# A change to a kernel

A Trainium2 kernel in Tile for eight cores. Each change is traced through the code before it is run; then its result is given, and at the end why.

## The inputs

From the reference program:

~~~python
D_MODEL = 1024
BATCH = 1
SEQ = 512
DEPTH = 2
N_A_LAYERS = DEPTH // 2
N_B_LAYERS = DEPTH - N_A_LAYERS
SSM_EXPAND = 2
D_INNER = SSM_EXPAND * D_MODEL
SSM_HEAD_DIM = 64
SSM_HEADS = D_INNER // SSM_HEAD_DIM
SSM_GROUPS = 4
SSM_HEADS_PER_GROUP = SSM_HEADS // SSM_GROUPS
SSM_STATE = 128
SSM_CONV = 4
SSM_CHUNK = 128
SSM_CONV_DIM = D_INNER + 2 * SSM_GROUPS * SSM_STATE
SSM_IN_DIM = D_INNER + SSM_CONV_DIM + SSM_HEADS
ATT_HEAD_DIM = 64
ATT_HEADS = D_MODEL // (2 * ATT_HEAD_DIM)
ATT_V_DIM = 2 * ATT_HEAD_DIM
ATT_BLOCK = 128
K_DIM = ATT_HEADS * 2 * ATT_HEAD_DIM
V_TOTAL = ATT_HEADS * ATT_V_DIM
NUM_BUCKETS = 32
MAX_DISTANCE = 128
FFN_DIM = 256 * ((8 * D_MODEL // 3 + 255) // 256)
FFN_CONV = 3
EPS = 1e-6
kernel_name = 'yoco_mamba2_diffattn_convffn'
~~~

The reference program's inputs, by name, type and shape, before any split over the cores:

~~~text
x: bfloat16 [1, 512, 1024]
ssm_ln_g: bfloat16 [1, 1024]
ssm_in_w: bfloat16 [1, 1024, 5152]
ssm_conv_w: bfloat16 [1, 4, 3072]
ssm_conv_b: bfloat16 [1, 3072]
ssm_dt_bias: bfloat16 [1, 32]
ssm_a_log: bfloat16 [1, 32]
ssm_d: bfloat16 [1, 32]
ssm_norm_g: bfloat16 [1, 2048]
ssm_out_w: bfloat16 [1, 2048, 1024]
kv_ln_g: bfloat16 [1024]
kv_w: bfloat16 [1024, 2048]
k_norm_g: bfloat16 [64]
rel_bias: bfloat16 [32, 8]
attn_ln_g: bfloat16 [1, 1024]
q_w: bfloat16 [1, 1024, 1024]
q_norm_g: bfloat16 [1, 64]
lam_vecs: bfloat16 [1, 4, 64]
subln_g: bfloat16 [1, 128]
attn_out_w: bfloat16 [1, 1024, 1024]
ffn_ln_g: bfloat16 [2, 1024]
ffn_up_w: bfloat16 [2, 1024, 5632]
ffn_conv_w: bfloat16 [2, 3, 5632]
ffn_conv_b: bfloat16 [2, 5632]
ffn_down_w: bfloat16 [2, 2816, 1024]
~~~

## The kernel

This version passes the check below.

~~~python
import math
import numpy as np
import concourse.bass as bass
import concourse.tile as tile
from concourse import mybir
BF = mybir.dt.bfloat16
H = mybir.dt.float16
F32 = mybir.dt.float32
I32 = mybir.dt.int32
A = mybir.ActivationFunctionType
M = mybir.AluOpType
X = mybir.AxisListType.X
C8 = ("core_a", "core_b", "hbm")
GROUPS = [list(range(8))]
EPS = 1e-6
LAM_INIT = 0.8 - 0.6 * math.exp(-0.3)
MAGIC = float(0x5F3759DF)
NEG = -30000.0
NCH = 2
TC = 512 // NCH
TS = TC // 8
NB = TC // 128
FT = [(0, 128), (128, 128), (256, 96)]
def input_shard_spec():
    return {
        "ssm_out_w": (None, C8, None),
        "ssm_norm_g": (None, C8),
        "ssm_dt_bias": (None, C8),
        "ssm_a_log": (None, C8),
        "ssm_d": (None, C8),
        "rel_bias": (None, C8),
        "q_w": (None, None, C8),
        "attn_out_w": (None, C8, None),
        "ffn_down_w": (None, C8, None),
    }
def _bucket(dist):
    n = np.maximum(dist, 0)
    nf = np.maximum(n, 1).astype(np.float32)
    large = 16 + (np.log(nf / np.float32(16)) / np.float32(math.log(8.0)) * np.float32(16)).astype(np.int32)
    return np.where(n < 16, n, np.minimum(large, 31))
def _constants():
    i = np.arange(128)
    ident = np.eye(128, dtype=np.float16)
    triu = (i[:, None] <= i[None, :]).astype(np.float16)
    maskgt = (i[:, None] > i[None, :]).astype(np.float16)
    ones = np.ones((128, 128), np.float16)
    blk = (i[:, None] // 64 == i[None, :] // 64).astype(np.float16)
    c16 = np.concatenate([ident, triu, maskgt, ones, blk], axis=1)
    m = np.arange(384)
    dist = 255 - m
    oh = np.zeros((32, 384), np.float16)
    oh[_bucket(dist), m] += 1
    oh[31, :] -= 1
    oh[:, dist < 0] = 0
    rowmask = np.where(dist < 0, NEG, 0.0).astype(np.float16)
    pad = np.zeros((128, 768), np.float16)
    pad[:32, :384] = oh
    pad[:, 384:] = rowmask[None]
    return np.concatenate([c16, pad], axis=1)
def kernel(tc: tile.TileContext, ins: dict, outs: list) -> None:
    nc = tc.nc
    V, S, P, T = nc.vector, nc.scalar, nc.gpsimd, nc.tensor
    E = mybir.EngineType
    out = outs[0]
    pid = nc.sync.partition_id()
    cdram = nc.inline_tensor(_constants(), name="kconst")
    with tc.sbuf_pool(name="wt", bufs=1) as wp, tc.sbuf_pool(name="wk", bufs=2) as kp, tc.psum_pool(
        name="ps", bufs=1
    ) as pp, tc.tile_pool(name="dr", bufs=1, space=bass.MemoryType.DRAM) as dp, tc.manual_schedule(
        engines={E.PE, E.DVE, E.Activation, E.SP}
    ):
        def mm(name):
            return pp.tile([128, 512], F32, name=name, tag="mm", bufs=4)
        def sx(name, shape=(128, 512), dtype=F32):
            return pp.tile(list(shape), dtype, name=name, tag="sx", bufs=4)
        def bc(ap, shape):
            return ap.to_broadcast(shape)
        def wload(dst, src):
            nc.sync.dma_start(out=dst, in_=src.rearrange("(k p) c -> p k c", p=128))
        xt = wp.tile([NCH * TS, 1024], BF, name="xt")
        nc.sync.dma_start(
            out=xt[:], in_=ins["x"][0].rearrange("(c r t) d -> r c t d", c=NCH, r=8)[bass.ds(pid, 1)].rearrange(
                "o c t d -> (o c) t d"
            )
        )
        kc = wp.tile([128, 1408], H, name="kc")
        nc.scalar.dma_start(out=kc[:, 0:640], in_=cdram[:, 0:640])
        ident, triu, maskgt, ones, blk = (kc[:, j * 128:(j + 1) * 128] for j in range(5))
        onehot, rowmask = kc[0:32, 640:1024], kc[:, 1024:1408]
        g0t = wp.tile([8, 128], BF, name="g0t")
        nc.scalar.dma_start(out=g0t[:], in_=ins["ssm_ln_g"][0].rearrange("(k p) -> k p", p=128))
        win = wp.tile([128, 8, 772], BF, name="win")
        gpo = (pid // 2) * 128
        ssm_in = ins["ssm_in_w"][0]
        pr = wp.tile([128, 704], BF, name="pr")
        V.memset(pr[:], 0.0)
        epst = wp.tile([128, 1], F32, name="epst")
        V.memset(epst[:], EPS)
        cw, cb = ins["ssm_conv_w"][0], ins["ssm_conv_b"]
        bv = wp.tile([128, 12], BF, name="bv")
        for j, nm in enumerate(("ssm_dt_bias", "ssm_a_log", "ssm_d")):
            P.dma_start(out=bv[:, 4 * j:4 * j + 4], in_=ins[nm][0:1, :].to_broadcast([128, 4]))
        wload(win[:, :, 768:772], ssm_in[:, bass.ds(pid * 4 + 5120, 4)])
        wload(win[:, :, 512:640], ssm_in[:, bass.ds(gpo + 4096, 128)])
        for q, n, src in ((0, 4, cw), (4, 1, cb)):
            nc.sync.dma_start(
                out=pr[q:q + n, 352:608].rearrange("k (h c) -> k h c", h=2),
                in_=src[:, 2048:3072].rearrange("k (h c) -> k h c", h=2)[:, :, bass.ds(gpo, 128)],
            )
            nc.sync.dma_start(out=pr[q:q + n, 0:256], in_=src[:, bass.ds(pid * 256, 256)])
        wload(win[:, :, 640:768], ssm_in[:, bass.ds(gpo + 4608, 128)])
        wload(win[:, :, 256:512], ssm_in[:, bass.ds(pid * 256 + 2048, 256)])
        gt = wp.tile([37, 128], BF, name="gt")
        def grow(r0, n, src):
            nc.sync.dma_start(out=gt[r0:r0 + n, :], in_=src)
        gate_n = [0]
        def gate(ap):
            gate_n[0] += 1
            t = wp.tile([1, 16], H, name=f"gate{gate_n[0]}")
            nc.sync.dma_start(out=t[:], in_=ap)
        wup, wdn = [None, None], [None, None]
        def load_ffn(l):
            u = wp.tile([128, 8, 704], BF, name=f"wup{l}")
            for h in range(2):
                wload(u[:, :, 352 * h:352 * h + 352], ins["ffn_up_w"][l][:, bass.ds(pid * 352 + 2816 * h, 352)])
            d = wp.tile([128, 3, 1024], BF, name=f"wdn{l}")
            dw = ins["ffn_down_w"][l]
            nc.sync.dma_start(out=d[:, 0:2, :], in_=dw[0:256, :].rearrange("(k p) c -> p k c", p=128))
            nc.sync.dma_start(out=d[0:96, 2, :], in_=dw[256:352, :])
            wup[l] = u
            wdn[l] = d
        wout = wp.tile([128, 2, 1024], BF, name="wout")
        wqkvh = wp.tile([128, 8, 384], H, name="wqkvh")
        wouth = wp.tile([128, 2, 1024], H, name="wouth")
        wo = wp.tile([128, 1024], BF, name="wo")
        lv = wp.tile([128, 4, 64], BF, name="lv")
        rb = wp.tile([32, 1], BF, name="rb")
        idb = wp.tile([128, 128], BF, name="idb")
        V.tensor_copy(idb[:], ident)
        S.preload_act_table_set("natural_log_exp_and_others")
        spare = []
        def fill(n=1):
            for _ in range(min(n, len(spare))):
                spare.pop(0)()
        pend = []
        def flush():
            while pend:
                pend.pop(0)()
        def table(name):
            S.preload_act_table_set(name)
        LNEXP, SILU = "natural_log_exp_and_others", "silu_and_others"
        def rsqrt(v, shape, name):
            y = kp.tile(shape, F32, name=name + "y")
            a = kp.tile(shape, F32, name=name + "a")
            V.tensor_scalar(y[:].bitcast(I32), v.bitcast(I32), -0.5, MAGIC, M.mult, M.add)
            for _ in range(2):
                V.tensor_tensor(a[:], y[:], y[:], M.mult)
                V.scalar_tensor_tensor(a[:], a[:], -0.5, v, M.mult, M.mult)
                V.scalar_tensor_tensor(y[:], a[:], 1.5, y[:], M.add, M.mult)
                flush()
            return y
        def rsqrt_act(v, shape, name, dtype=F32, **kw):
            y = kp.tile(shape, F32, name=name + "l", bufs=1)
            S.activation(y[:], v, A.Ln, **kw)
            z = kp.tile(shape, dtype, name=name + "e", bufs=1)
            S.activation(z[:], y[:], A.Exp, scale=-0.5)
            return z
        g0p = sx("g0p", (128, 8), BF)
        T.transpose(g0p[:], g0t[:], idb[0:8, 0:8])
        g0 = wp.tile([128, 8], F32, name="g0")
        V.tensor_copy(g0[:], g0p[:])
        xp = sx("xp", (128, 8, NCH * TS), BF)
        for k in range(8):
            T.transpose(xp[:, k, :], xt[:, k * 128:(k + 1) * 128], idb[0:NCH * TS, 0:NCH * TS])
        xres = [wp.tile([128, 8, TS], F32, name=f"xres{c}") for c in range(NCH)]
        xalls = [None] * NCH
        xgs = [None] * NCH
        sqs = [None] * NCH
        def norm1(c, gain):
            xr = xres[c]
            sq = kp.tile([128, 8, TS], BF, name="sq")
            S.activation(sq[:], xr[:], A.Square)
            xg = xr
            if gain is not None:
                xg = kp.tile([128, 8, TS], F32, name="xg")
                V.tensor_tensor(xg[:], xr[:], bc(gain.unsqueeze(2), [128, 8, TS]), M.mult)
            sqs[c], xgs[c] = sq, xg
        def norm2(c, act=False):
            sq, xg = sqs[c], xgs[c]
            ss = sx("ss")
            for k in range(8):
                T.matmul(ss[:, :TS], ones, sq[:, k, :], start=k == 0, stop=k == 7)
            if act:
                r = rsqrt_act(ss[:, :TS], [128, TS], "nr", bias=epst[:], scale=1.0 / 1024)
            else:
                v = kp.tile([128, TS], F32, name="nv")
                V.tensor_scalar(v[:], ss[:, :TS], 1.0 / 1024, EPS, M.mult, M.add)
                r = rsqrt(v[:], [128, TS], "nr")
            xh = kp.tile([128, 8, TS], H, name="xh")
            V.tensor_tensor(xh[:], xg[:], bc(r[:].unsqueeze(1), [128, 8, TS]), M.mult)
            xall = kp.tile([128, 8, 8, TS], H, name="xall")
            with tc.collective(replica_groups=GROUPS, shared_outs=[xall[:]], sems=1, stream=c) as cc:
                inc = cc.remote_dma_broadcast_einops(
                    xall[:].rearrange("p r k t -> p r (k t)"),
                    xh[:].rearrange("p k t -> p (k t)"),
                    remote_sem=cc.sems[0],
                    repeat="R p f -> S p R f",
                )
                cc.wait_inc(cc.sems[0], inc, acquire=[xall[:]])
            xalls[c] = xall
        recs = [None] * NCH
        def exchange(c, snd, width, dtype):
            rec = kp.tile([128, 8, width], dtype, name="rec", tag="rec")
            with tc.collective(replica_groups=GROUPS, shared_outs=[rec[:]], sems=1, stream=c) as cc:
                inc = cc.remote_dma_broadcast_einops(
                    rec[:], snd[:], remote_sem=cc.sems[0], rearrange="R p S f -> S p R f"
                )
                cc.wait_inc(cc.sems[0], inc, acquire=[rec[:]])
            recs[c] = rec
        def project(snd, lhs, rhs):
            n = len(rhs)
            def part(ps, dd, ks):
                for j in range(2):
                    for k in ks:
                        T.matmul(ps[:, j * TC:(j + 1) * TC], lhs(k, 2 * dd + j), rhs[k], start=k == 0, stop=k == n - 1)
            def put(eng, ps, dd, j0, j1):
                o = snd[:, :, (2 * dd + j0) * TS:(2 * dd + j1) * TS].rearrange("p s (j t) -> p j s t", t=TS)
                i = ps[:, j0 * TC:j1 * TC].rearrange("p (j s t) -> p j s t", s=8, t=TS)
                if eng is S:
                    S.copy(o, i)
                else:
                    V.tensor_copy(o, i)
            for dd in range(3):
                ps = mm("pj")
                part(ps, dd, range(n))
                put(S, ps, dd, 0, 2)
            for j, eng in ((0, V), (1, S)):
                ps = mm("pj")
                for k in range(n):
                    T.matmul(ps[:, j * TC:(j + 1) * TC], lhs(k, 6 + j), rhs[k], start=k == 0, stop=k == n - 1)
                put(eng, ps, 3, j, j + 1)
        def reduce_add(c, rec):
            sm = sx("sm")
            for r in range(8):
                T.matmul(sm[:, :TC], ident, rec[:, r, 0:TC], start=r == 0, stop=r == 7)
            xr = xres[c][:].rearrange("p k t -> p (k t)")
            V.tensor_tensor(xr, xr, sm[:, :TC], M.add)
        def warm(n):
            ps = sx("warm")
            for _ in range(n):
                T.matmul(ps[:], ident, kc[:, 0:512], start=True, stop=True)
        for c in range(NCH):
            V.tensor_copy(xres[c][:], xp[:, :, c * TS:(c + 1) * TS])
            norm1(c, g0[:])
            norm2(c, act=True)
            warm(4 if c == 0 else 2)
        par = wp.tile([128, 6, 48], F32, name="par")
        pcols = [(0, 128), (128, 128), (256, 96), (352, 128), (480, 128), (608, 96)]
        pssm = [0, 1, 3, 4]
        def params(b, r0, r1):
            o, n = pcols[b]
            tp = sx("tp", (128, 48), BF)
            T.transpose(tp[0:n, 0:r1], pr[0:r1, o:o + n], idb[0:r1, 0:r1])
            V.tensor_copy(par[0:n, b, r0:r1], tp[0:n, r0:r1])
        dsm = wp.tile([128, 18, 128], H, name="dsm")
        bvf = wp.tile([128, 12], F32, name="bvf")
        aneg = wp.tile([128, 4], F32, name="aneg")
        dch = wp.tile([128, 2], F32, name="dch")
        def sdiag(i):
            for k in range(4):
                V.tensor_scalar(dsm[:, 4 * i + k, :], ident, par[:, pssm[i], k:k + 1], None, M.mult)
        def dskip():
            for i in range(2):
                V.tensor_scalar(dsm[:, 16 + i, :], ident, dch[:, i:i + 1], None, M.mult)
        for i in (2, 3, 0, 1):
            params(pssm[i], 0, 5)
        sdiag(2)
        V.tensor_copy(bvf[:], bv[:])
        S.activation(aneg[:], bvf[:, 4:8], A.Exp)
        for j in range(2):
            dv = bvf[64 * j:64 * j + 64, 8:12].rearrange("p (t j) -> p t j", j=2)[:, :, j]
            V.tensor_copy(dch[64 * j:64 * j + 64, :], dv)
        idf = wp.tile([4, 4], F32, name="idf")
        V.tensor_copy(idf[:], ident[0:4, 0:4])
        g = wp.tile([128, 37], F32, name="g")
        dff = wp.tile([128, 36, 128], H, name="dff")
        def gains():
            gp = sx("gp", (128, 38), BF)
            T.transpose(gp[:, 0:37], gt[:], idb[0:37, 0:37])
            V.tensor_copy(g[:], gp[:, 0:37])
        def fold_out():
            for k in range(2):
                V.tensor_scalar(wouth[:, k, :], wout[:, k, :], g[:, 32 + k:33 + k], None, M.mult)
        def fdiag(l, b, k):
            o, n = pcols[b]
            return lambda: V.tensor_scalar(
                dff[0:n, 18 * l + 3 * b + k, 0:n],
                ident[0:n, 0:n],
                par[0:n, b, 32 + 3 * l + k:33 + 3 * l + k],
                None,
                M.mult,
            )
        gate(xalls[0][0:1, 7, 7, 0:16])
        wload(win[:, :, 0:256], ssm_in[:, bass.ds(pid * 256, 256)])
        nc.sync.dma_start(out=wout[:], in_=ins["ssm_out_w"][0].rearrange("(k p) c -> p k c", p=128))
        grow(0, 16, ins["ffn_ln_g"].rearrange("l (k p) -> (l k) p", p=128))
        grow(32, 2, ins["ssm_norm_g"][0].rearrange("(k p) -> k p", p=128))
        grow(16, 8, ins["kv_ln_g"][:].rearrange("(k p) -> k p", p=128))
        grow(24, 8, ins["attn_ln_g"][0].rearrange("(k p) -> k p", p=128))
        grow(34, 1, ins["subln_g"][:, :])
        for h in range(2):
            nc.sync.dma_start(out=gt[35:36, 64 * h:64 * h + 64], in_=ins["q_norm_g"][0:1, :])
            nc.sync.dma_start(out=gt[36:37, 64 * h:64 * h + 64], in_=ins["k_norm_g"][:].unsqueeze(0))
        for q, n, src in (
            (32, 6, ins["ffn_conv_w"].rearrange("l k c -> (l k) c")),
            (38, 2, ins["ffn_conv_b"]),
        ):
            nc.sync.dma_start(
                out=pr[q:q + n, :].rearrange("k (h c) -> k h c", h=2),
                in_=src.rearrange("k (h c) -> k h c", h=2)[:, :, bass.ds(pid * 352, 352)],
            )
        load_ffn(0)
        sue = wp.tile([128, 4, 3 + 512], H, name="sue")
        V.memset(sue[:, :, 0:3], 0.0)
        sxb = wp.tile([128, 4, 512], H, name="sxb")
        dt = wp.tile([128, 4, 4], F32, name="dt")
        a16 = wp.tile([128, 4, 4], H, name="a16")
        st32 = wp.tile([128, 4, 64], F32, name="st32")
        st16 = wp.tile([128, 4, 64], H, name="st16")
        dec = wp.tile([128, 4, 4, 128], H, name="dec")
        ebc = wp.tile([128, 4, 4, 128], H, name="ebc")
        wde = wp.tile([128, 4, 4], F32, name="wde")
        dtw = [None] * NCH
        def steps(c):
            dq = sx("dq")
            for k in range(8):
                T.matmul(dq[0:4, :TC], win[:, k, 768:772], xalls[c][:, :, k, :], start=k == 0, stop=k == 7)
            dqs = kp.tile([4, TC], F32, name="dqs")
            V.tensor_copy(dqs[:], dq[0:4, :TC])
            dtw[c] = dqs
        def steps2(c):
            dqs = dtw[c]
            w = sx("dtw")
            bl = slice(c * NB, c * NB + NB)
            for b in range(NB):
                T.transpose(w[:, 4 * b:4 * b + 4], dqs[:, b * 128:b * 128 + 128], idf[:])
            shp = [128, NB, 4]
            d = kp.tile(shp, F32, name="dtr")
            V.tensor_tensor(
                d[:],
                w[:, 0:4 * NB].rearrange("p (n h) -> p n h", h=4),
                bc(bvf[:, 0:4].unsqueeze(1), shp),
                M.add,
            )
            na = kp.tile(shp, F32, name="dna")
            V.scalar_tensor_tensor(na[:], d[:], -1.0, d[:], M.mult, M.min)
            S.activation(na[:], na[:], A.Exp)
            S.activation(na[:], na[:], A.Ln, bias=1.0)
            V.scalar_tensor_tensor(dt[:, bl, :], d[:], 0.0, na[:], M.max, M.add)
            V.scalar_tensor_tensor(a16[:, bl, :], dt[:, bl, :], -1.0, bc(aneg[:].unsqueeze(1), shp), M.mult, M.mult)
            dtw[c] = w
        ams = [None] * 4
        def decay0(n):
            am = kp.tile([128, 4, 128], H, name="am")
            V.tensor_tensor(
                am[:],
                bc(maskgt.unsqueeze(1), [128, 4, 128]),
                bc(a16[:, n, :].unsqueeze(2), [128, 4, 128]),
                M.mult,
            )
            ams[n] = am
        def decay(n):
            am = ams[n]
            eb = sx("eb")
            for h in range(4):
                T.matmul(eb[:, h * 128:h * 128 + 128], bc(a16[:, n, h:h + 1], [128, 128]), triu, start=True, stop=True)
            S.activation(ebc[:, n].rearrange("p h l -> p (h l)"), eb[:], A.Exp)
            sg = sx("sg")
            for h in range(4):
                T.matmul(sg[:, h * 128:h * 128 + 128], am[:, h, :], triu, start=True, stop=True)
            S.activation(dec[:, n].rearrange("p h l -> p (h l)"), sg[:], A.Exp)
            w, b = dtw[n // NB], n % NB
            T.matmul(w[:, 16 + 4 * b:20 + 4 * b], maskgt, a16[:, n, :], start=True, stop=True)
        def decay2(c):
            bl = slice(c * NB, c * NB + NB)
            wv = wde[:, bl, :].rearrange("p n h -> p (n h)")
            S.activation(wv, dtw[c][:, 16:16 + 4 * NB], A.Exp)
            V.tensor_tensor(wde[:, bl, :], wde[:, bl, :], dt[:, bl, :], M.mult)
        def mamba(c):
            xall = xalls[c]
            t0 = c * TC
            def inproj(c0):
                ps = mm("ip")
                for k in range(8):
                    T.matmul(ps[:, :TC], win[:, k, c0:c0 + 128], xall[:, :, k, :], start=k == 0, stop=k == 7)
                return ps
            def pre(i):
                ps = inproj(256 + 128 * i)
                S.copy(sue[:, i, 3 + t0:3 + t0 + TC], ps[:, :TC])
            def conv(i):
                cv = mm("cv")
                for k in range(4):
                    T.matmul(cv[:, :TC], dsm[:, 4 * i + k, :], sue[:, i, t0 + k:t0 + k + TC], start=k == 0, stop=k == 3)
                S.activation(sxb[:, i, t0:t0 + TC], cv[:, :TC], A.Silu, bias=par[:, pssm[i], 4:5])
            gz = kp.tile([128, 2, TC], H, name="gz")
            if c == 0:
                steps(0)
                sdiag(3)
                pre(2)
                steps2(0)
                steps(1)
                decay0(0)
                decay0(1)
                pre(3)
                decay(0)
                steps2(1)
                pre(0)
                decay(1)
                decay0(2)
                decay0(3)
                sdiag(0)
                decay2(0)
                pre(1)
                decay(2)
                sdiag(1)
                dskip()
                decay(3)
                decay2(1)
                z0 = inproj(0)
                gains()
                for b in range(6):
                    params(b, 32, 40)
                z1 = inproj(128)
                table(SILU)
                fold_out()
                fill(6)
            else:
                pre(2)
                pre(3)
                table(LNEXP)
                yield
                pre(0)
                pre(1)
                yield
                table(SILU)
                z0 = inproj(0)
                z1 = inproj(128)
            conv(2)
            conv(3)
            for i, ps in enumerate((z0, z1)):
                S.activation(gz[:, i, :], ps[:, :TC], A.Silu)
            yield
            mts = []
            for b in range(NB):
                n = c * NB + b
                tl = slice(n * 128, n * 128 + 128)
                cb_ = sx("cb")
                T.matmul(cb_[:, 0:128], sxb[:, 2, tl], sxb[:, 3, tl], start=True, stop=True)
                cbm = kp.tile([128, 128], H, name="cbm")
                V.tensor_tensor(cbm[:], cb_[:, 0:128], triu, M.mult)
                mt = kp.tile([128, 4, 128], H, name="mt")
                V.tensor_tensor(mt[:], dec[:, n], bc(cbm[:].unsqueeze(1), [128, 4, 128]), M.mult)
                mts.append(mt)
            conv(0)
            conv(1)
            yield
            y2 = kp.tile([128, 2, TC], H, name="y2")
            xs = []
            for b in range(NB):
                n = c * NB + b
                tl = slice(n * 128, n * 128 + 128)
                xtk = sx("xtk", (128, 3, 128), H)
                for j in (2, 0, 1):
                    T.transpose(xtk[:, j, :], sxb[:, j, tl], ident)
                xts = kp.tile([128, 3, 128], H, name="xts")
                S.copy(xts[:], xtk[:])
                xv = xts[:, 0:2, :].rearrange("p j (q d) -> p (j q) d", d=64)
                xw = cx = None
                bt = xts[:, 2, :]
                if n < 3:
                    xw = kp.tile([128, 4, 64], H, name="xw")
                    V.tensor_tensor(xw[:], xv, bc(wde[:, n, :].unsqueeze(2), [128, 4, 64]), M.mult)
                xdt = kp.tile([128, 4, 64], H, name="xdt")
                V.tensor_tensor(xdt[:], xv, bc(dt[:, n, :].unsqueeze(2), [128, 4, 64]), M.mult)
                if n > 0:
                    cx = kp.tile([128, 4, 128], H, name="cx")
                    V.tensor_tensor(cx[:], ebc[:, n], bc(sxb[:, 3, tl].unsqueeze(1), [128, 4, 128]), M.mult)
                xs.append((xw, bt, xdt, cx))
            yield
            def update(n, sv):
                if n == 0:
                    S.copy(st16[:], sv)
                    V.tensor_copy(st32[:], sv)
                else:
                    V.tensor_tensor(st32[:], st32[:], bc(ebc[:, n, :, 127:128], [128, 4, 64]), M.mult)
                    V.tensor_tensor(st32[:], st32[:], sv, M.add)
                    V.tensor_copy(st16[:], st32[:])
            for b in range(NB):
                n = c * NB + b
                tl = slice(n * 128, n * 128 + 128)
                xw, bt, xdt, cx = xs[b]
                sv = None
                if n < 3:
                    sps = sx("sps")
                    T.matmul(sps[:, 0:256], bt, xw[:].rearrange("p h d -> p (h d)"), start=True, stop=True)
                    sv = sps[:, 0:256].rearrange("p (h d) -> p h d", h=4)
                yps = mm("yps")
                for h in range(4):
                    yo = yps[64 * (h % 2):64 * (h % 2) + 64, (h // 2) * 128:(h // 2) * 128 + 128]
                    T.matmul(yo, dsm[:, 16 + h // 2, 64 * (h % 2):64 * (h % 2) + 64], sxb[:, h // 2, tl], start=True, stop=False)
                    T.matmul(yo, xdt[:, h, :], mts[b][:, h, :], start=False, stop=n == 0)
                    if n > 0:
                        T.matmul(yo, st16[:, h, :], cx[:, h, :], start=False, stop=True)
                if n in (0, 2):
                    update(n, sv)
                def gated():
                    V.tensor_tensor(
                        y2[:, :, b * 128:b * 128 + 128],
                        yps[:, 0:256].rearrange("p (i l) -> p i l", i=2),
                        gz[:, :, b * 128:b * 128 + 128],
                        M.mult,
                    )
                if n == 3:
                    pend.append(gated)
                else:
                    gated()
                if n == 1:
                    update(n, sv)
                yield
            flush()
            ysq = kp.tile([128, 2, TC], BF, name="ysq")
            S.activation(ysq[:], y2[:], A.Square)
            W = TC + 2 * TS
            sndi = kp.tile([128, 8, W // 2], I32, name="sndm", tag="snd")
            snd = sndi[:].bitcast(H)
            project(snd, lambda k, d: wouth[:, k, d * 128:d * 128 + 128], [y2[:, 0, :], y2[:, 1, :]])
            ssy = sx("ssy")
            for i in range(2):
                T.matmul(ssy[:, :TC], ones, ysq[:, i, :], start=i == 0, stop=i == 1)
            V.tensor_copy(sndi[:, :, TC // 2:W // 2].bitcast(F32), ssy[:, :TC].rearrange("p (s t) -> p s t", s=8))
            exchange(c, sndi, W // 2, I32)
        g16s = [None] * NCH
        def group_scale(c):
            W = TC + 2 * TS
            reci = recs[c]
            rec = reci[:].bitcast(H)
            rs = reci[:, :, TC // 2:W // 2].bitcast(F32).rearrange("p (g j) t -> p g j t", j=2)
            gv = kp.tile([128, 4, TS], F32, name="gv")
            V.tensor_tensor(gv[:], rs[:, :, 0, :], rs[:, :, 1, :], M.add)
            g16 = rsqrt_act(gv[:], [128, 4, TS], "gr", H, bias=epst[:], scale=1.0 / 512)
            rs2 = kp.tile([128, 8, TC], H, name="rs2", tag="rs2", bufs=1)
            for r in range(8):
                V.tensor_tensor(
                    rs2[:, r, :].rearrange("p (k t) -> p k t", k=8),
                    rec[:, r, 0:TC].rearrange("p (k t) -> p k t", k=8),
                    bc(g16[:, r // 2, :].unsqueeze(1), [128, 8, TS]),
                    M.mult,
                )
            recs[c] = rs2
        fue = [None, None]
        def ffn(l, c):
            xall = xalls[c]
            t0 = c * TC
            pbi = 38 + l
            if c == 0:
                fue[l] = wp.tile([128, 6, 2 + 512], H, name=f"fue{l}", tag="fue")
                V.memset(fue[l][:, :, 0:2], 0.0)
            ue = fue[l]
            hid = kp.tile([128, 3, TC], H, name="hid")
            def up(m):
                o, n = FT[m]
                ps = mm("up")
                for j in range(2):
                    for k in range(8):
                        T.matmul(
                            ps[0:n, j * TC:(j + 1) * TC],
                            wup[l][:, k, 352 * j + o:352 * j + o + n],
                            xall[:, :, k, :],
                            start=k == 0,
                            stop=k == 7,
                        )
                uv = ue[0:n, :, 2 + t0:2 + t0 + TC].rearrange("p (j m) t -> p j m t", j=2)[:, :, m, :]
                S.copy(uv, ps[0:n, :].rearrange("p (j t) -> p j t", j=2))
            def conv(m):
                o, n = FT[m]
                cv = mm("fcv")
                for j in range(2):
                    b = m + 3 * j
                    for k in range(3):
                        T.matmul(
                            cv[0:n, j * TC:(j + 1) * TC],
                            dff[0:n, 18 * l + 3 * b + k, 0:n],
                            ue[0:n, b, t0 + k:t0 + k + TC],
                            start=k == 0,
                            stop=k == 2,
                        )
                sg = kp.tile([128, TC], H, name="fsg", bufs=3)
                S.activation(sg[0:n, :], cv[0:n, 0:TC], A.Silu, bias=par[0:n, m, pbi:pbi + 1])
                def gating():
                    V.scalar_tensor_tensor(
                        hid[0:n, m, :], cv[0:n, TC:2 * TC], par[0:n, m + 3, pbi:pbi + 1], sg[0:n, :], M.add, M.mult
                    )
                if m == 2:
                    pend.append(gating)
                else:
                    gating()
            if l == 0 and c == 0:
                table(LNEXP)
            up(0)
            yield
            up(1)
            yield
            if c == 0:
                table(SILU)
            conv(0)
            yield
            up(2)
            yield
            conv(1)
            yield
            conv(2)
            yield
            flush()
            snd = kp.tile([128, 8, TC], H, name="sndf", tag="snd")
            project(
                snd,
                lambda k, d: wdn[l][0:FT[k][1], k, d * 128:d * 128 + 128],
                [hid[0:n, m, :] for m, (o, n) in enumerate(FT)],
            )
            exchange(c, snd, TC, H)
        kT = wp.tile([128, 512], H, name="kT")
        vt = wp.tile([128, 4, 128], H, name="vt")
        lam = wp.tile([128, 1], F32, name="lam")
        sgl = wp.tile([128, 1], F32, name="sgl")
        qkgc = wp.tile([128, 1], F32, name="qkgc")
        dbias = wp.tile([128, 256], H, name="dbias")
        lams = wp.tile([128, 2], F32, name="lams")
        wqkv = wp.tile([128, 8, 384], BF, name="wqkv")
        def load_attention():
            wload(wqkv[:, :, 0:128], ins["q_w"][0])
            wload(wqkv[:, :, 128:256], ins["kv_w"][:, bass.ds(pid * 128, 128)])
            wload(wqkv[:, :, 256:384], ins["kv_w"][:, bass.ds(pid * 128 + 1024, 128)])
            nc.sync.dma_start(out=kc[:, 640:1408], in_=cdram[:, 640:1408])
            nc.sync.dma_start(
                out=lv[:].rearrange("p a b -> p (a b)"),
                in_=ins["lam_vecs"][0].rearrange("a b -> (a b)").unsqueeze(0).to_broadcast([128, 256]),
            )
            nc.sync.dma_start(out=rb[:], in_=ins["rel_bias"][:, :])
            nc.sync.dma_start(out=wo[:], in_=ins["attn_out_w"][0])
        def bias_tile():
            rbp = sx("rbp")
            T.matmul(rbp[:, :384], bc(rb[:], [32, 128]), onehot, start=True, stop=True)
            rrow = wp.tile([128, 384], H, name="rrow")
            V.tensor_tensor(rrow[:], rbp[:, :384], rowmask, M.add)
            rdr = dp.tile([128 * 384], H, name="rdr")
            nc.sync.dma_start(out=rdr[:].rearrange("(p f) -> p f", p=128), in_=rrow[:])
            nc.sync.dma_start(
                out=dbias[:], in_=rdr[127:127 + 128 * 383].rearrange("(q w) -> q w", w=383)[:, 0:256]
            )
            V.tensor_scalar(sgl[:], g[:, 34:35], 1.0 - LAM_INIT, None, M.mult)
            V.scalar_tensor_tensor(qkgc[:], g[:, 35:36], 0.125, g[:, 36:37], M.mult, M.mult)
            lamt = wp.tile([128, 2, 64], F32, name="lamt")
            lv2 = lv[:].rearrange("p (a b) d -> p a b d", b=2)
            V.tensor_tensor(lamt[:], lv2[:, :, 0, :], lv2[:, :, 1, :], M.mult)
            V.tensor_reduce(lams[:], lamt[:], X, M.add)
        def fold_qkv(k, a, b, gi):
            return lambda: V.tensor_scalar(wqkvh[:, k, a:b], wqkv[:, k, a:b], g[:, gi + k:gi + k + 1], None, M.mult)
        def attention(c):
            xall = xalls[c]
            def chan(dst, o):
                for k in range(8):
                    T.matmul(dst, wqkvh[:, k, o:o + 128], xall[:, :, k, :], start=k == 0, stop=k == 7)
            if c == 0:
                table(LNEXP)
            ps = mm("qk")
            chan(ps[:, 0:TC], 0)
            chan(ps[:, TC:2 * TC], 128)
            sq = kp.tile([128, 2 * TC], BF, name="qsq")
            S.activation(sq[:], ps[:], A.Square)
            if c == 0:
                lame = wp.tile([128, 2], F32, name="lame")
                S.activation(lame[:], lams[:], A.Exp)
                V.tensor_tensor(lam[:], lame[:, 1:2], lame[:, 0:1], M.subtract)
                V.tensor_scalar(lam[:], lam[:], -LAM_INIT, None, M.add)
            pv = mm("pv")
            chan(pv[:, 0:TC], 256)
            yield
            ssq = sx("ssq")
            T.matmul(ssq[:], blk, sq[:], start=True, stop=True)
            r = rsqrt_act(ssq[:], [128, 2 * TC], "qr", bias=epst[:], scale=1.0 / 64)
            vv = kp.tile([128, TC], H, name="vv")
            V.tensor_copy(vv[:], pv[:, 0:TC])
            vp = sx("vp", (128, 2, 128), H)
            for b in range(NB):
                T.transpose(vp[:, b, :], vv[:, b * 128:b * 128 + 128], ident)
            S.copy(vt[:, c * NB:c * NB + NB, :], vp[:])
            V.tensor_tensor(kT[:, c * TC:(c + 1) * TC], ps[:, TC:2 * TC], r[:, TC:2 * TC], M.mult)
            qT = kp.tile([128, TC], H, name="qT")
            V.scalar_tensor_tensor(qT[:], ps[:, 0:TC], qkgc[:], r[:, 0:TC], M.mult, M.mult)
            yield
            es, ds = [], []
            for b in range(NB):
                n = c * NB + b
                w = (n + 1) * 128
                for j in range(2):
                    lg = mm("lg")
                    h = slice(64 * j, 64 * j + 64)
                    T.matmul(lg[:, 0:w], qT[h, b * 128:b * 128 + 128], kT[h, 0:w], start=True, stop=False)
                    bw = min(w, 256)
                    T.matmul(lg[:, w - bw:w], ident, dbias[:, 256 - bw:256], start=False, stop=True)
                    mx = kp.tile([128, 1], F32, name="mx", bufs=4)
                    V.tensor_reduce(mx[:], lg[:, 0:w], X, M.max, negate=True)
                    e = kp.tile([128, 512], H, name="e", bufs=4)
                    s = kp.tile([128, 1], F32, name="s", bufs=4)
                    S.activation(e[:, 0:w], lg[:, 0:w], A.Exp, bias=mx[:], accum_out=s[:])
                    es.append(e)
                    ds.append(s)
            yield
            op = sx("op")
            for b in range(NB):
                n = c * NB + b
                dg = kp.tile([128, 2, 128], H, name="dg")
                for j in range(2):
                    s = ds[2 * b + j]
                    V.reciprocal(s[:], s[:])
                    if j == 0:
                        V.tensor_scalar(dg[:, j, :], ident, s[:], None, M.mult)
                    else:
                        V.tensor_scalar(dg[:, j, :], ident, s[:], lam[:], M.mult, M.mult)
                pt = sx("pt")
                for k in range(n + 1):
                    for j in range(2):
                        T.matmul(
                            pt[:, k * 128:k * 128 + 128],
                            es[2 * b + j][:, k * 128:k * 128 + 128],
                            dg[:, j, :],
                            start=j == 0,
                            stop=j == 1,
                        )
                pts = kp.tile([128, 512], H, name="pts")
                w = (n + 1) * 128
                if b == 0:
                    S.copy(pts[:, 0:w], pt[:, 0:w])
                else:
                    h = w // 2
                    S.copy(pts[:, 0:h], pt[:, 0:h])
                    V.tensor_copy(pts[:, h:w], pt[:, h:w])
                yield
                for k in range(n + 1):
                    T.matmul(
                        op[:, b * 128:b * 128 + 128], vt[:, k, :], pts[:, k * 128:k * 128 + 128], start=k == 0, stop=k == n
                    )
            osq = kp.tile([128, TC], BF, name="osq")
            S.activation(osq[:], op[:, 0:TC], A.Square)
            yield
            oss = sx("oss")
            T.matmul(oss[:, 0:TC], ones, osq[:], start=True, stop=True)
            ro = rsqrt_act(oss[:, 0:TC], [128, TC], "ro", bias=epst[:], scale=1.0 / 128)
            oT = kp.tile([128, TC], H, name="oT")
            V.scalar_tensor_tensor(oT[:], op[:, 0:TC], sgl[:], ro[:], M.mult, M.mult)
            yield
            snd = kp.tile([128, 8, TC], H, name="snda", tag="snd")
            project(snd, lambda k, d: wo[:, d * 128:d * 128 + 128], [oT[:]])
            exchange(c, snd, TC, H)
        def final(c):
            rec = recs[c]
            sm = sx("sm")
            for r in range(8):
                T.matmul(sm[:, :TC], ident, rec[:, r, 0:TC], start=r == 0, stop=r == 7)
            xb = kp.tile([128, 8 * TS], BF, name="xb")
            V.tensor_tensor(xb[:], xres[c][:].rearrange("p k t -> p (k t)"), sm[:, :TC], M.add)
            xpt = sx("xpt", (128, 2, 128), BF)
            for k in range(8):
                q = k // 2
                T.transpose(xpt[TS * q:TS * q + TS, k % 2, :], xb[:, k * TS:(k + 1) * TS], idb[:])
            fo = kp.tile([128, 256], BF, name="fo")
            V.tensor_copy(fo[:], xpt[:].rearrange("p k d -> p (k d)"))
            fin = kp.tile([128, 8, 256], BF, name="fin", tag="xall")
            with tc.collective(replica_groups=GROUPS, shared_outs=[fin[:]], sems=1, stream=c) as cc:
                inc = cc.remote_dma_broadcast_einops(fin[:], fo[:], remote_sem=cc.sems[0], repeat="R p f -> S p R f")
                cc.wait_inc(cc.sems[0], inc, acquire=[fin[:]])
            for q in range(4):
                (nc.sync, nc.scalar)[q % 2 if c else 0].dma_start(
                    out=out[0, c * TC:(c + 1) * TC, q * 256:(q + 1) * 256].rearrange("(r t) f -> t r f", t=TS),
                    in_=fin[TS * q:TS * q + TS, :, :],
                )
        def run(stage, *hooks):
            i = 0
            for i, _ in enumerate(stage):
                for at, call in hooks:
                    if at == i:
                        call()
        def resid(c, gain):
            def go():
                reduce_add(c, recs[c])
                norm1(c, gain)
            return go
        def after(c, act=False):
            return lambda: norm2(c, act)
        def seq(*calls):
            def go():
                for f in calls:
                    f()
            return go
        g1, g3 = g[:, 0:8], g[:, 8:16]
        load_attention()
        load_ffn(1)
        spare += [fdiag(0, b, k) for b in (0, 3, 1, 4, 2, 5) for k in range(3)]
        run(mamba(0), (4, lambda: fill(6)))
        run(
            mamba(1),
            (0, lambda: fill(6)),
            (1, lambda: group_scale(0)),
            (3, resid(0, g1)),
            (6, after(0)),
        )
        spare += [fold_qkv(k, a, b, gi) for k in range(8) for a, b, gi in ((0, 128, 24), (128, 384, 16))]
        run(
            ffn(0, 0),
            (0, lambda: fill(4)),
            (1, lambda: group_scale(1)),
            (2, resid(1, g1)),
            (4, after(1)),
        )
        bias_tile()
        att = [None] * NCH
        def begin(c):
            att[c] = attention(c)
            next(att[c])
        run(
            ffn(0, 1),
            (0, resid(0, None)),
            (1, after(0)),
            (2, lambda: fill(len(spare))),
            (5, lambda: begin(0)),
        )
        spare += [fdiag(1, b, k) for b in (0, 3, 1, 4, 2, 5) for k in range(3)]
        run(att[0], (0, lambda: fill(6)), (1, resid(1, None)), (2, after(1, True)), (4, lambda: fill(4)))
        f1 = ffn(1, 0)
        run(
            attention(1),
            (0, lambda: fill(4)),
            (1, resid(0, g3)),
            (2, after(0, True)),
            (3, lambda: fill(len(spare))),
            (4, lambda: next(f1)),
            (5, lambda: next(f1)),
        )
        run(f1, (1, resid(1, g3)), (2, after(1)))
        run(ffn(1, 1), (4, lambda: final(0)))
        final(1)
~~~

## The check

Each version is built for the chip and then run in the instruction-level simulator with its race detector on. The run must end, and the outputs must be finite and agree with the reference within bounds. A version can fail by a data race, a semaphore race, a deadlock, NaN or inf, wrong values, a read of memory that it has not written, or a refusal by the build. The simulator fills memory that was never written with NaN and refuses most reads of bytes that still belong to an earlier tile. Tile gives a tile its slot at its first write; tiles of one tag take their slots in the order in which the code first writes them, while other ready work may be reordered; a deadlock over slots is found when the kernel is built.

## Change 1, to the kernel above

~~~diff
--- before.py
+++ after.py
@@ -100,6 +100,17 @@
         bv = wp.tile([128, 12], BF, name="bv")
         for j, nm in enumerate(("ssm_dt_bias", "ssm_a_log", "ssm_d")):
             P.dma_start(out=bv[:, 4 * j:4 * j + 4], in_=ins[nm][0:1, :].to_broadcast([128, 4]))
+        gt = wp.tile([37, 128], BF, name="gt")
+        def grow(r0, n, src):
+            P.dma_start(out=gt[r0:r0 + n, :], in_=src)
+        grow(0, 16, ins["ffn_ln_g"].rearrange("l (k p) -> (l k) p", p=128))
+        grow(32, 2, ins["ssm_norm_g"][0].rearrange("(k p) -> k p", p=128))
+        grow(16, 8, ins["kv_ln_g"][:].rearrange("(k p) -> k p", p=128))
+        grow(24, 8, ins["attn_ln_g"][0].rearrange("(k p) -> k p", p=128))
+        grow(34, 1, ins["subln_g"][:, :])
+        for h in range(2):
+            P.dma_start(out=gt[35:36, 64 * h:64 * h + 64], in_=ins["q_norm_g"][0:1, :])
+            P.dma_start(out=gt[36:37, 64 * h:64 * h + 64], in_=ins["k_norm_g"][:].unsqueeze(0))
         wload(win[:, :, 768:772], ssm_in[:, bass.ds(pid * 4 + 5120, 4)])
         wload(win[:, :, 512:640], ssm_in[:, bass.ds(gpo + 4096, 128)])
         for q, n, src in ((0, 4, cw), (4, 1, cb)):
@@ -110,9 +121,6 @@
             nc.sync.dma_start(out=pr[q:q + n, 0:256], in_=src[:, bass.ds(pid * 256, 256)])
         wload(win[:, :, 640:768], ssm_in[:, bass.ds(gpo + 4608, 128)])
         wload(win[:, :, 256:512], ssm_in[:, bass.ds(pid * 256 + 2048, 256)])
-        gt = wp.tile([37, 128], BF, name="gt")
-        def grow(r0, n, src):
-            nc.sync.dma_start(out=gt[r0:r0 + n, :], in_=src)
         gate_n = [0]
         def gate(ap):
             gate_n[0] += 1
@@ -183,7 +191,7 @@
             xg = xr
             if gain is not None:
                 xg = kp.tile([128, 8, TS], F32, name="xg")
-                V.tensor_tensor(xg[:], xr[:], bc(gain.unsqueeze(2), [128, 8, TS]), M.mult)
+                P.tensor_tensor(xg[:], xr[:], bc(gain.unsqueeze(2), [128, 8, TS]), M.mult)
             sqs[c], xgs[c] = sq, xg
         def norm2(c, act=False):
             sq, xg = sqs[c], xgs[c]
@@ -303,14 +311,7 @@
         gate(xalls[0][0:1, 7, 7, 0:16])
         wload(win[:, :, 0:256], ssm_in[:, bass.ds(pid * 256, 256)])
         nc.sync.dma_start(out=wout[:], in_=ins["ssm_out_w"][0].rearrange("(k p) c -> p k c", p=128))
-        grow(0, 16, ins["ffn_ln_g"].rearrange("l (k p) -> (l k) p", p=128))
-        grow(32, 2, ins["ssm_norm_g"][0].rearrange("(k p) -> k p", p=128))
-        grow(16, 8, ins["kv_ln_g"][:].rearrange("(k p) -> k p", p=128))
-        grow(24, 8, ins["attn_ln_g"][0].rearrange("(k p) -> k p", p=128))
-        grow(34, 1, ins["subln_g"][:, :])
-        for h in range(2):
-            nc.sync.dma_start(out=gt[35:36, 64 * h:64 * h + 64], in_=ins["q_norm_g"][0:1, :])
-            nc.sync.dma_start(out=gt[36:37, 64 * h:64 * h + 64], in_=ins["k_norm_g"][:].unsqueeze(0))
+        load_ffn(0)
         for q, n, src in (
             (32, 6, ins["ffn_conv_w"].rearrange("l k c -> (l k) c")),
             (38, 2, ins["ffn_conv_b"]),
@@ -319,7 +320,6 @@
                 out=pr[q:q + n, :].rearrange("k (h c) -> k h c", h=2),
                 in_=src.rearrange("k (h c) -> k h c", h=2)[:, :, bass.ds(pid * 352, 352)],
             )
-        load_ffn(0)
         sue = wp.tile([128, 4, 3 + 512], H, name="sue")
         V.memset(sue[:, :, 0:3], 0.0)
         sxb = wp.tile([128, 4, 512], H, name="sxb")
@@ -427,13 +427,10 @@
                 decay(3)
                 decay2(1)
                 z0 = inproj(0)
-                gains()
-                for b in range(6):
-                    params(b, 32, 40)
                 z1 = inproj(128)
                 table(SILU)
+                gains()
                 fold_out()
-                fill(6)
             else:
                 pre(2)
                 pre(3)
@@ -463,6 +460,9 @@
                 mts.append(mt)
             conv(0)
             conv(1)
+            if c == 0:
+                for b in range(6):
+                    params(b, 32, 40)
             yield
             y2 = kp.tile([128, 2, TC], H, name="y2")
             xs = []
@@ -804,9 +804,10 @@
             return go
         g1, g3 = g[:, 0:8], g[:, 8:16]
         load_attention()
-        load_ffn(1)
         spare += [fdiag(0, b, k) for b in (0, 3, 1, 4, 2, 5) for k in range(3)]
         run(mamba(0), (4, lambda: fill(6)))
+        gate(recs[0].bitcast(H)[0:1, 7, 0:16])
+        load_ffn(1)
         run(
             mamba(1),
             (0, lambda: fill(6)),
@@ -820,7 +821,7 @@
             (0, lambda: fill(4)),
             (1, lambda: group_scale(1)),
             (2, resid(1, g1)),
-            (4, after(1)),
+            (3, after(1)),
         )
         bias_tile()
         att = [None] * NCH
~~~

### Trace

1. Hunks in order.
 - `gt` and `grow` move up, and its nine DMAs go from `nc.sync` to `P` (SBUF tile [37,128] BF).
 - The old definition is removed.
 - `norm1`: the gain multiply goes from `V` to `P`, writing `xg` (F32, kp, 2 slots).
 - After the first gate, the `grow` calls leave the SP queue. `load_ffn(0)` now stands before the `pr` rows 32..39 loads.
 - `mamba(0)`: `gains()` moves behind `table(SILU)`, the six `params(b, 32, 40)` move behind `conv(1)`, and `fill(6)` is deleted.
 - Top level: `load_ffn(1)` moves behind `run(mamba(0))`, after a new `gate(recs[0].bitcast(H)[0:1, 7, 0:16])`.
 - `ffn(0,0)`: the hook `after(1)` moves from index 4 to 3.

2. Are all `gt` bytes written before `gains()`? The rows are 0..15, 16..23, 24..31, 32..33, 34, and 35 and 36 in two halves of 64. That makes 37 rows of 128 columns, which is the whole operand of `T.transpose(gp[:, 0:37], gt[:], ...)`. The DMAs come earlier in the code, so Tile's dependency tracking makes the transpose wait for them. Source and destination are both BF, as before, so no cast enters. Closed.

3. Is the Pool `tensor_tensor` legal? `xr` is `xres[c]`, SBUF F32. `gain` is `g0` or a slice of `g`, both SBUF F32 copies, and `xg` is SBUF. The Trainium skill's PSUM page bars GpSimd from PSUM, and no operand lies there. `xres` is written by DVE and `xg` is read by DVE in `norm2`. Both are cross-engine accesses to tiles that Tile tracks, so semaphores are generated. Closed.

4. Who writes `g` before its readers? `gains()` writes columns 0..36 and `fold_out()` follows at once, reading columns 32 and 33. `wout` is loaded by SP earlier. `g1` is first read in `resid(0, g1)`, in the run of `mamba(1)`. Closed. The `gp` tile takes an `sx` slot after `decay2(1)`, the last reader of both `dtw` tiles, so those long-lived slots are already free of pending work.

5. Do the moved `params(b, 32, 40)` precede every reader of `par` columns 32..39? They now stand before yield index 1 of `mamba(0)`. The first `fdiag` can run only from a `fill`. The deleted `fill(6)` was before yield 0. The first remaining one is the hook at index 4, after index 1. `pr` rows 32..39 are loaded by SP, and rows 5..31 hold the memset zeros. Closed for `par`.

6. Does the new gate hang SP? `recs[0]` is the I32 `rec` tile set by `exchange(0, ...)` at the end of `mamba(0)`. The gate DMA waits for that collective, which depends on `mamba(0)` and on weights already queued in front. `load_ffn(1)` sits behind it and serves only `ffn(1, ...)`. No wait runs backwards. The index [0:1, 7, 0:16] in fp16 lies in a row of 2·160 = 320 halves (W = 256 + 64 = 320), so it is in bounds. `.bitcast` is called on the tile instead of on `tile[:]`; the printed lines do not show the tile class, so this is left open.

7. Does the removed `fill(6)` leave `spare` short? The list is filled by `spare += [fdiag(0, b, k) for b in (0, 3, 1, 4, 2, 5) for k in range(3)]`, which is 18 closures. Previously they went 6 in `mamba(0)`, 6 at its index 4 and 6 at index 0 of `mamba(1)`: 18, the list empty before `ffn(0, 0)`.

8. Counts after the change. `mamba(0)` yields: 0 after `gz`, 1 after the convs, 2 after `xs`, 3 and 4 in the block loop. So `(4, lambda: fill(6))` fires once and pops b=0 and b=3. In `mamba(1)`, index 0 pops b=1 and b=4. That is 12, and b=2 and b=5 (six closures) remain. Then `spare += [fold_qkv ...]` appends 16 behind them.

9. `ffn(0, 0)` has the hook `(0, lambda: fill(4))`. It pops b=2 with k=0,1,2 and b=5 with k=0. The remaining hooks are `group_scale(1)`, `resid(1, g1)` and `after(1)`. Does any of these call `fill`? `group_scale` and `reduce_add` contain none. `norm2` calls `rsqrt`, which calls `flush()`, and that drains `pend`, not `spare`. `ffn` itself also calls only `flush()`. So `fdiag(0, 5, 1)` and `fdiag(0, 5, 2)` are not issued during `ffn(0, 0)`.

10. What does `conv(m)` read? `conv(0)` uses b=0 and 3, `conv(1)` uses b=1 and 4: all written. `conv(2)` has n = 96. With j=1, b = 2 + 3 = 5, and k runs 0, 1, 2 over `dff[0:n, 18 * l + 3 * b + k, 0:n]`, the indices 15, 16 and 17. Index 15 is written. Indices 16 and 17 are not.

11. Could a later write rescue it? The next pop is in the run of `ffn(0, 1)`, `(2, lambda: fill(len(spare)))`, issued after `ffn(0, 0)` has ended. In code order the matmul reads come first, so Tile records that write as write-after-read and holds it behind the matmul. PE and DVE are also in the `manual_schedule` set. `dff` is one tile of `wp` with bufs=1, and no memset covers it. Slots 16 and 17 are therefore never written at that point, on every schedule, and the simulator holds NaN there. The matmul would carry it into `cv[0:96, 256:512]`, then `hid`, then the exchange.

12. Moving `after(1)` to index 3: `resid(1, g1)` runs at index 2, so `sqs[1]` and `xgs[1]` exist. `pend` is empty then, because the m=2 gating is appended later. The `load_ffn(0)` reorder changes only SP's order, with separate destinations. Both closed.

13. Weighing. Certain on any schedule is the read of `dff` slots 16 and 17 in `ffn(0, 0)`'s `conv(2)` before any write, caused by deleting one `fill(6)` without making up its six closures. The tile-level `bitcast` is only a possibility. The forecast is a failure by a read of memory never written, with NaN as its follow-on form.

Verdict before the run: it reads memory that it has not written, or goes out of bounds (chance of passing: 3 in 100).

### Result

The version read memory that it had not written, or went out of bounds.

~~~text
concourse.bass_interp.WorkerFailure: Worker process crashed during simulation: 1 (exit code 1), 2 (exit code 1), 3 (exit code 1), 4 (exit code 1), 5 (exit code 1), 6 (exit code 1), 7 (exit code 1), 8 (exit code 1)
Worker 1 raised RuntimeError: Attempt to read data for sbuf tensor dff_254 (id: 43) accessed memory that's uninitialized
(The other workers' errors are in this exception's `raised`, and on stderr.)
~~~

## Trying a fix

Steps 8 to 11 found this fault. The uninitialised `dff_254` in worker 1's message is the tile `dff`, whose indices 16 and 17 wait in `spare` behind the deleted `fill(6)`. A repair must issue six more closures before `ffn(0, 0)` and after the moved `params(b, 32, 40)`.

~~~diff
--- before.py
+++ after.py
@@ -806,5 +806,5 @@
         load_attention()
         spare += [fdiag(0, b, k) for b in (0, 3, 1, 4, 2, 5) for k in range(3)]
-        run(mamba(0), (4, lambda: fill(6)))
+        run(mamba(0), (2, lambda: fill(6)), (4, lambda: fill(6)))
         gate(recs[0].bitcast(H)[0:1, 7, 0:16])
         load_ffn(1)
~~~

Index 2 of `mamba(0)` comes after the moved `params(b, 32, 40)`, so `par` is written. Six closures there, six at index 4 and six at index 0 of `mamba(1)` make 18, and `dff` is complete before `ffn(0, 0)`. No tile is added. The main risk is a fault behind the first one, in the Pool multiply, the new gate or the earlier `after(1)`. The run already got past the build, so this weighs little. Chance of passing: 90 in 100.

The patched version passed the check.

The run confirms that the six pops at index 2 of `mamba(0)` cure the fault; nothing was run on a chip. "must issue six more closures before `ffn(0, 0)`" is false: two more pops before `conv(2)` suffice, so `fill(6)` for `fill(4)` at index 0 of `ffn(0, 0)` would serve too. "`dff` is complete before `ffn(0, 0)`" holds only for its indices 0 to 17, those of layer 0; a later `spare` list writes 18 to 35, for layer 1. The patch keeps the change's other hunks, none proven alone, and gives up only part of the later placing of these writes.

## Why change 1 failed

A slice written by a closure queued in `spare` is written only when a `fill` pops it. This rule comes from the code's pop counts. Before the change the `fill(6)` in front of yield 0 of `mamba(0)` protected the read, giving 6 + 6 + 6 = 18. A chip would be harmed as well: the matmuls would take leftover SBUF bytes as convolution weights.

The trace in hindsight. The forecast was right, and steps 8 to 10 decided it. One clause of step 4 is false: it calls `decay2(1)` the last reader of both `dtw` tiles, but `decay2(c)` reads only `dtw[c]`, so the last reader of the first tile is `decay2(0)`. Both calls come before `gains()`, so the step's conclusion holds and the forecast does not rest on it. Step 6 left open whether `.bitcast` may be called on the tile. The run got past the build, and the patched version keeps that gate and passes, which settles it. The NaN follow-on in steps 11 and 13 was not seen, because the simulator refused the read first.

To carry over. When a change deletes or moves a call that pops a fixed number from a queue of deferred writes, recount the pops up to each reader of the written tile, index by index. A closure still queued when a reader of its slice is issued means that the slice is unwritten when it is read, if no memset or other write covers it.
